# A change to a kernel

A Trainium2 kernel in Tile for eight cores. Each change is traced through the code before it is run; then its result is given, and at the end why.

## The inputs

From the reference program:

~~~python
D_MODEL = 1024
BATCH = 1
SEQ = 512
DEPTH = 2
N_META = 16
EPS = 1e-6
NEG_INF = -1e30
N_A_LAYERS = DEPTH // 2
N_B_LAYERS = DEPTH - N_A_LAYERS
SSM_EXPAND = 2
D_INNER = SSM_EXPAND * D_MODEL
SSM_HEADDIM = 64
SSM_HEADS = D_INNER // SSM_HEADDIM
SSM_GROUPS = 8
SSM_HPG = SSM_HEADS // SSM_GROUPS
SSM_STATE = 128
SSM_CONV = 4
SSM_CHUNK = 256
CONV_DIM = D_INNER + 2 * SSM_GROUPS * SSM_STATE
IN_PROJ_DIM = D_INNER + CONV_DIM + SSM_HEADS
DIFF_HEADS = 8
DIFF_HEAD_DIM = D_MODEL // DIFF_HEADS // 2
DIFF_VDIM = 2 * DIFF_HEAD_DIM
Q_BLOCK = 128
REL_BUCKETS = 32
REL_MAX_DIST = 128
FFN_HIDDEN = (((8 * D_MODEL + 2) // 3) + 255) // 256 * 256
kernel_name = "yoco_mamba2_diffattn_hybrid"
~~~

## The kernel

This version passes the check below.

~~~python
import math
import numpy as np
import concourse.bass as bass
from concourse import mybir
BF = mybir.dt.bfloat16
F16 = mybir.dt.float16
F32 = mybir.dt.float32
ACT = mybir.ActivationFunctionType
ALU = mybir.AluOpType
AX = mybir.AxisListType
L = 528
EPS = 1e-6
CB = [0, 96, 184, 272, 400, 528]
TB = [0, 16, 144, 272, 400, 528]
HB = [0, 272, 528]
HID = [(0, 128), (128, 128), (256, 96)]
LAMBDA_INIT = 0.8 - 0.6 * math.exp(-0.3)
DBG = None
def input_shard_spec():
    X = ("core_a", "core_b", "hbm")
    return {
        "ssm_out_w": (None, None, X),
        "w_q": (None, None, X),
        "w_o": (None, None, X),
        "ffn_w_down": (None, None, X),
        "rel_bias": (None, X),
        "ssm_d": (None, X),
        "ssm_a_log": (None, X),
        "ssm_dt_bias": (None, X),
        "ssm_norm_w": (None, X),
        "final_norm_w": (X,),
    }
def _bucket_onehot():
    oh = np.zeros((33, 383), np.float32)
    for m in range(383):
        n = 255 - m
        if n < 0:
            oh[32, m] = -1e30
            continue
        if n < 16:
            b = n
        else:
            v = np.float32(math.log(np.float32(n) / np.float32(16))) / np.float32(math.log(8.0))
            b = min(16 + int(np.float32(v * np.float32(16))), 31)
        oh[b, m] += 1.0
        oh[31, m] -= 1.0
    return oh
def kernel(tc, ins, outs):
    from contextlib import ExitStack
    import ml_dtypes
    nc = tc.nc
    out = outs[0]
    bf16 = ml_dtypes.bfloat16
    with ExitStack() as es:
        _body(nc, tc, ins, out, es, bf16)
def _body(nc, tc, ins, out, es, bf16):
    cst = es.enter_context(tc.tile_pool(name="cst", bufs=1))
    tmp = es.enter_context(tc.tile_pool(name="tmp", bufs=2))
    psp = es.enter_context(tc.tile_pool(name="psp", bufs=1, space=bass.MemoryType.PSUM))
    drp = es.enter_context(tc.tile_pool(name="drp", bufs=1, space=bass.MemoryType.DRAM))
    V, S, G, T, SP = nc.vector, nc.scalar, nc.gpsimd, nc.tensor, nc.sync
    def sb(shape, dt, name, tag=None):
        return cst.tile(shape, dt, name=name, tag=tag or name)
    def tp(shape, dt, name, bufs=2):
        return tmp.tile(shape, dt, name=name, tag=name, bufs=bufs)
    def mmps(name="mm", dt=F32, shape=(128, 512)):
        return psp.tile(list(shape), dt, name=name, tag="mm", bufs=3)
    def lgps(name="lg", dt=F32, shape=(128, 512)):
        return psp.tile(list(shape), dt, name=name, tag="lg", bufs=3)
    def tpps(name="tp", dt=F32, shape=(128, 512)):
        return psp.tile(list(shape), dt, name=name, tag="tp", bufs=2)
    k = np.arange(128)
    cmat = np.concatenate(
        [
            np.eye(128),
            (k[:, None] > k[None, :]).astype(np.float32),
            (k[:, None] <= k[None, :]).astype(np.float32),
            np.ones((128, 128)),
        ],
        axis=1,
    ).astype(bf16)
    cm_d = nc.inline_tensor(cmat, name="cmat_c")
    oh_d = nc.inline_tensor(_bucket_onehot().astype(bf16), name="ohc_c")
    cm = sb([128, 512], BF, "cm")
    id16 = sb([128, 128], F16, "id16")
    ident, strict, tri, ones = (cm[:, i * 128 : (i + 1) * 128] for i in range(4))
    pid = SP.partition_id()
    x, meta = ins["x"], ins["meta_tokens"]
    xt = sb([128, 5, 1024], BF, "xt", "ovl_b")
    SP.dma_start(out=cm[:], in_=cm_d[:, :])
    SP.dma_start(out=xt[0:16, 0, :], in_=meta[:, :])
    SP.dma_start(out=xt[16:96, 0, :], in_=x[0, 0:80, :])
    win = sb([128, 8, 772], BF, "win", "ovl_a")
    inw = ins["ssm_in_w"][0]
    def ld_in(dst0, n, src):
        SP.dma_start(
            out=win[:, :, dst0 : dst0 + n],
            in_=inw[:, bass.ds(src, n)].rearrange("(k p) n -> p k n", p=128),
        )
    NR = 50
    prow = sb([NR, 128], BF, "prow")
    R_CW, R_CB, R_SN, R_N00, R_N01, R_N10, R_KV, R_N11, R_FN, R_SL = 0, 16, 20, 22, 30, 31, 39, 47, 48, 49
    nw = ins["norm_w"]
    r8 = lambda ap: ap.rearrange("(r c) -> r c", c=128)
    S.dma_start(out=prow[R_N00 : R_N00 + 8, :], in_=r8(nw[0, 0, :]))
    for c in range(1, 3):
        S.dma_start(out=xt[0 : CB[c + 1] - CB[c], c, :], in_=x[0, CB[c] - 16 : CB[c + 1] - 16, :])
    ld_in(256, 256, 2048 + pid * 256)
    cw = ins["ssm_conv_w"][0]
    cbi = ins["ssm_conv_b"][0:1]
    for j in range(4):
        src = pid * 256 + j * 128 if j < 2 else 2048 + (j - 2) * 1024 + pid * 128
        SP.dma_start(out=prow[R_CW + 4 * j : R_CW + 4 * j + 4, :], in_=cw[:, bass.ds(src, 128)])
        SP.dma_start(out=prow[R_CB + j : R_CB + j + 1, :], in_=cbi[:, bass.ds(src, 128)])
    S.dma_start(out=prow[R_SN : R_SN + 2, :], in_=r8(ins["ssm_norm_w"][0, :]))
    S.dma_start(out=prow[R_N10 : R_N10 + 8, :], in_=r8(nw[1, 0, :]))
    S.dma_start(out=prow[R_KV : R_KV + 8, :], in_=r8(ins["kv_norm_w"][:]))
    S.dma_start(out=prow[R_FN : R_FN + 1, :], in_=r8(ins["final_norm_w"][:]))
    S.dma_start(out=prow[R_SL : R_SL + 1, :], in_=ins["subln_w"][0:1, :])
    SP.dma_start(out=prow[R_N01 : R_N01 + 1, :], in_=nw[0, 1:2, bass.ds(pid * 128, 128)])
    SP.dma_start(out=prow[R_N11 : R_N11 + 1, :], in_=nw[1, 1:2, bass.ds(pid * 128, 128)])
    small = sb([128, 12], BF, "small")
    for i, nme in enumerate(("ssm_dt_bias", "ssm_a_log", "ssm_d")):
        S.dma_start(out=small[:, 4 * i : 4 * i + 4], in_=ins[nme][0:1, :].partition_broadcast(128))
    ld_in(512, 128, 4096 + pid * 128)
    ld_in(640, 128, 5120 + pid * 128)
    ld_in(768, 4, 6144 + pid * 4)
    for c in range(3, 5):
        SP.dma_start(out=xt[0:128, c, :], in_=x[0, CB[c] - 16 : CB[c + 1] - 16, :])
    ld_in(0, 256, pid * 256)
    xo = sb([128, 5, 128], BF, "xo")
    SP.dma_start(out=xo[0:16, 0, :], in_=meta[:, bass.ds(pid * 128, 128)])
    SP.dma_start(out=xo[:, 1:5, :], in_=x[0, :, bass.ds(pid * 128, 128)].rearrange("(t p) n -> p t n", p=128))
    wout = sb([128, 16, 128], BF, "wout")
    SP.dma_start(out=wout[:], in_=ins["ssm_out_w"][0].rearrange("(k p) n -> p k n", p=128))
    wgu, wdn = [], []
    def ld_ffn(l):
        g = sb([128, 8, 704], BF, f"wgu{l}", "ovl_a" if l else None)
        for i in range(2):
            SP.dma_start(
                out=g[:, :, i * 352 : i * 352 + 352],
                in_=ins["ffn_w_gu"][l][:, bass.ds(i * 2816 + pid * 352, 352)].rearrange("(k p) n -> p k n", p=128),
            )
        d = sb([128, 8, 3, 128], BF, f"wdn{l}", "ovl_b" if l else None)
        wd = ins["ffn_w_down"][l].rearrange("(r q) n -> r q n", q=352)
        for t, (o, n) in enumerate(HID):
            SP.dma_start(out=d[0:n, :, t, :], in_=wd[:, o : o + n, :].rearrange("r p n -> p r n"))
        wgu.append(g)
        wdn.append(d)
    ld_ffn(0)
    wq = sb([128, 8, 128], F16, "wq")
    wkv = sb([128, 8, 256], F16, "wkv")
    wo = sb([128, 8, 128], BF, "wo")
    SP.dma_start(out=wq[:].bitcast(BF), in_=ins["w_q"][0].rearrange("(k p) n -> p k n", p=128))
    for i in range(2):
        SP.dma_start(
            out=wkv[:, :, i * 128 : i * 128 + 128].bitcast(BF),
            in_=ins["w_kv"][:, bass.ds(i * 1024 + pid * 128, 128)].rearrange("(k p) n -> p k n", p=128),
        )
    lamv = sb([128, 4, 64], BF, "lamv")
    for i, nme in enumerate(("lam_q1", "lam_k1", "lam_q2", "lam_k2")):
        SP.dma_start(out=lamv[:, i, :], in_=ins[nme][0:1, :].partition_broadcast(128))
    oh = sb([33, 383], BF, "oh")
    tab = sb([33, 1], BF, "tab")
    SP.dma_start(out=oh[:], in_=oh_d[:, :])
    SP.dma_start(out=tab[0:32, :], in_=ins["rel_bias"][:, :])
    SP.dma_start(out=wo[:], in_=ins["w_o"][0].rearrange("(k p) n -> p k n", p=128))
    V.tensor_copy(out=id16[:], in_=ident)
    mhalf = sb([128, 8], F32, "mhalf")
    V.memset(mhalf[:], -0.5)
    V.memset(tab[32:33, :], 1.0)
    def rstd_of(ss, kk, n, name):
        t = tp([128, 8], F32, "rst")
        V.tensor_scalar(out=t[:, :kk], in0=ss, scalar1=1.0 / n, scalar2=EPS, op0=ALU.mult, op1=ALU.add)
        r = tp([128, 8], F32, name, bufs=3)
        G.tensor_tensor(out=r[:, :kk], in0=t[:, :kk], in1=mhalf[:, :kk], op=ALU.pow)
        return r
    def bcast(r, tiles, ps):
        for i, Q, off in tiles:
            dg = tp([128, 128], F16, "dgb", bufs=4)
            V.tensor_scalar(out=dg[:Q, :Q], in0=id16[:Q, :Q], scalar1=r[:Q, i : i + 1], scalar2=None, op0=ALU.mult)
            T.matmul(ps[:, off : off + Q], ones[:Q, :], dg[:Q, :Q], start=True, stop=True)
    NS = 48
    outs_bufs = []
    def gbuf(shape, dt, name):
        t = sb(shape, dt, name)
        outs_bufs.append(t)
        return t
    Yb = [gbuf([128, 8, 2 * (CB[c + 1] - CB[c])], F16, f"Yb{c}") for c in range(5)]
    HN = [272, 256]
    Hb = [[gbuf([128, 8, HN[h]], F16, f"Hb{s}{h}") for h in range(2)] for s in range(2)]
    Hb += [[Hb[s][h][:, :, 0:256] for h in range(2)] for s in range(2)]
    Sb = [[gbuf([128, 8, 3], F32, f"Sb{s}{h}") for h in range(2)] for s in range(4)]
    Fb = [[[gbuf([HID[t][1], 8, HN[h]], F16, f"Fb{h}{t}") for t in range(3)] for h in range(2)]]
    Fb.append(Fb[0])
    Ob = [Yb[3], Yb[4]]
    cc = es.enter_context(
        tc.collective(replica_groups=[list(range(8))], shared_outs=[t[:] for t in outs_bufs], sems=NS)
    )
    semi = iter(cc.sems)
    def ag(dst, src):
        s = next(semi)
        cc.remote_dma_broadcast_einops(dst, src, remote_sem=s, repeat="R p f -> S p R f")
        cc.wait_inc(s, 16, acquire=[dst])
    prm = sb([128, NR], F32, "prm")
    pps = tpps("prmps", BF, (128, 1024))
    T.transpose(pps[:, :NR], prow[:, :], ident[:NR, :NR])
    V.tensor_copy(out=prm[:], in_=pps[:, :NR])
    hcb = sb([128, 4], F32, "hcb")
    V.tensor_scalar(out=hcb[:], in0=prm[:, R_CB : R_CB + 4], scalar1=0.5, scalar2=None, op0=ALU.mult)
    uT = sb([128, 8, L], F16, "uT")
    ss0 = sb([128, 5], F32, "ss0")
    V.memset(ss0[:], 0.0)
    for c in range(5):
        Q = CB[c + 1] - CB[c]
        pt = mmps("xT", BF, (128, 1024))
        for kk in range(8):
            T.transpose(pt[:, kk * 128 : kk * 128 + Q], xt[:Q, c, kk * 128 : kk * 128 + 128], ident[:Q, :Q])
        jk = tp([128, 1024], BF, "jk", bufs=1)
        S.activation(out=jk[:Q, :], in_=xt[:Q, c, :], func=ACT.Square, accum_out=ss0[:Q, c : c + 1])
        V.tensor_tensor(
            out=uT[:, :, CB[c] : CB[c + 1]],
            in0=pt[:].rearrange("p (k q) -> p k q", k=8)[:, :, :Q],
            in1=prm[:, R_N00 : R_N00 + 8].unsqueeze(2).to_broadcast([128, 8, Q]),
            op=ALU.mult,
        )
    rs0 = sb([128, 5], F32, "rs0")
    t0 = tp([128, 8], F32, "rst")
    V.tensor_scalar(out=t0[:, :5], in0=ss0[:], scalar1=1.0 / 1024, scalar2=EPS, op0=ALU.mult, op1=ALU.add)
    G.tensor_tensor(out=rs0[:], in0=t0[:, :5], in1=mhalf[:, :5], op=ALU.pow)
    rb0 = []
    for h in range(2):
        ps = tpps("rb0ps")
        cs = (0, 1, 2) if h == 0 else (3, 4)
        bcast(rs0, [(c, CB[c + 1] - CB[c], CB[c] - HB[h]) for c in cs], ps)
        rb = sb([128, HN[h]], F16, f"rb0{h}")
        S.activation(out=rb[:], in_=ps[:, : HN[h]], func=ACT.Copy)
        rb0.append(rb)
    dtx = sb([128, 5, 4], F32, "dtx")
    V.memset(dtx[:], 0.0)
    dps = tpps("dtps")
    for c in range(5):
        Q = CB[c + 1] - CB[c]
        for kk in range(8):
            T.matmul(
                dps[:Q, 4 * c : 4 * c + 4], uT[:, kk, CB[c] : CB[c + 1]], win[:, kk, 768:772], start=kk == 0, stop=kk == 7
            )
    for c in range(5):
        Q = CB[c + 1] - CB[c]
        V.scalar_tensor_tensor(
            out=dtx[:Q, c, :], in0=dps[:Q, 4 * c : 4 * c + 4], scalar=rs0[:Q, c : c + 1], in1=small[:Q, 0:4],
            op0=ALU.mult, op1=ALU.add,
        )
    nab = sb([128, 5, 4], F32, "nab")
    V.tensor_scalar(out=nab[:], in0=dtx[:], scalar1=-1.0, scalar2=None, op0=ALU.mult)
    V.tensor_tensor(out=nab[:], in0=dtx[:], in1=nab[:], op=ALU.min)
    S.activation(out=nab[:], in_=nab[:], func=ACT.Exp)
    lnb = sb([128, 5, 4], F32, "lnb")
    S.activation(out=lnb[:], in_=nab[:], func=ACT.Ln, bias=1.0)
    dt = sb([128, 5, 4], F32, "dt")
    V.scalar_tensor_tensor(out=dt[:], in0=dtx[:], scalar=0.0, in1=lnb[:], op0=ALU.max, op1=ALU.add)
    negA = sb([128, 4], F32, "negA")
    S.activation(out=negA[:], in_=small[:, 4:8], func=ACT.Exp)
    V.tensor_scalar(out=negA[:], in0=negA[:], scalar1=-1.0, scalar2=None, op0=ALU.mult)
    dA = sb([128, 5, 4], F32, "dA")
    V.tensor_tensor(out=dA[:], in0=dt[:], in1=negA[:].unsqueeze(1).to_broadcast([128, 5, 4]), op=ALU.mult)
    dAb = sb([128, 5, 4], F16, "dAb")
    V.tensor_copy(out=dAb[:], in_=dA[:])
    dgc = sb([128, 16, 128], BF, "dgc")
    for i in range(16):
        V.tensor_scalar(out=dgc[:, i, :], in0=ident, scalar1=prm[:, R_CW + i : R_CW + i + 1], scalar2=None, op0=ALU.mult)
    dcol = sb([128, 2], F32, "dcol")
    for j in range(2):
        V.tensor_copy(out=dcol[0:64, j : j + 1], in_=small[0:64, 8 + 2 * j : 9 + 2 * j])
        V.tensor_copy(out=dcol[64:128, j : j + 1], in_=small[64:128, 9 + 2 * j : 10 + 2 * j])
    ddg = sb([128, 2, 128], BF, "ddg")
    for j in range(2):
        V.tensor_scalar(out=ddg[:, j, :], in0=ident, scalar1=dcol[:, j : j + 1], scalar2=None, op0=ALU.mult)
    hown = sb([128, L], F32, "hown")
    def load_hown():
        pt = tpps("xoT", BF, (128, 1024))
        for t in range(5):
            Q = TB[t + 1] - TB[t]
            T.transpose(pt[:, TB[t] : TB[t + 1]], xo[:Q, t, :], ident[:Q, :Q])
        V.tensor_copy(out=hown[:], in_=pt[:, :L])
    def fold_qkv():
        G.tensor_tensor(
            out=wq[:], in0=wq[:].bitcast(BF), in1=prm[:, R_N10 : R_N10 + 8].unsqueeze(2).to_broadcast([128, 8, 128]), op=ALU.mult
        )
        G.tensor_tensor(
            out=wkv[:], in0=wkv[:].bitcast(BF), in1=prm[:, R_KV : R_KV + 8].unsqueeze(2).to_broadcast([128, 8, 256]), op=ALU.mult
        )
    lam = sb([128, 1], F32, "lam")
    Tb = sb([128, 2, 256], BF, "Tb")
    def setup_attn():
        lt = sb([128, 2, 64], F32, "lt")
        ls = sb([128, 2], F32, "ls")
        for i in range(2):
            V.tensor_tensor(out=lt[:, i, :], in0=lamv[:, 2 * i, :], in1=lamv[:, 2 * i + 1, :], op=ALU.mult)
        V.tensor_reduce(out=ls[:], in_=lt[:], axis=AX.X, op=ALU.add)
        S.activation(out=ls[:], in_=ls[:], func=ACT.Exp)
        V.tensor_tensor(out=lam[:], in0=ls[:, 1:2], in1=ls[:, 0:1], op=ALU.subtract)
        V.tensor_scalar(out=lam[:], in0=lam[:], scalar1=LAMBDA_INIT, scalar2=None, op0=ALU.subtract)
        fps = lgps("fps")
        T.matmul(fps[:, :383], tab[:].to_broadcast([33, 128]), oh[:], start=True, stop=True)
        f32t = sb([128, 383], F32, "f32t")
        V.tensor_copy(out=f32t[:], in_=fps[:, :383])
        fhl = sb([128, 2, 383], BF, "fhl")
        V.tensor_copy(out=fhl[:, 0, :], in_=f32t[:])
        V.tensor_tensor(out=fhl[:, 1, :], in0=f32t[:], in1=fhl[:, 0, :], op=ALU.subtract)
        sk = drp.tile([2, 128, 385], BF, name="sk")
        base = sk[:]
        wr = bass.AP(tensor=base.tensor, offset=base.offset, ap=[[385, 128], [128 * 385, 2], [1, 383]])
        rd = bass.AP(tensor=base.tensor, offset=base.offset + 127, ap=[[384, 128], [128 * 385, 2], [1, 256]])
        SP.dma_start(out=wr, in_=fhl[:])
        SP.dma_start(out=Tb[:], in_=rd)
    xpre = sb([128, 4, 3 + L], F16, "xpre")
    V.memset(xpre[:, :, 0:3], 0.0)
    xbc = sb([128, 4, L], F16, "xbc")
    sz = sb([128, 2, L], F16, "sz")
    def in_proj(h):
        n0, n1 = HB[h], HB[h + 1]
        n = n1 - n0
        for m in (0, 1, 2, 3, 4, 5):
            col = 256 + m * 128 if m < 4 else (m - 4) * 128
            ps = mmps()
            for kk in range(8):
                T.matmul(ps[:, :n], win[:, kk, col : col + 128], uT[:, kk, n0:n1], start=kk == 0, stop=kk == 7)
            if m < 4:
                V.tensor_tensor(out=xpre[:, m, 3 + n0 : 3 + n1], in0=ps[:, :n], in1=rb0[h][:], op=ALU.mult)
                cp = mmps("cv")
                for q in range(4):
                    T.matmul(
                        cp[:, :n], dgc[:, m * 4 + q, :], xpre[:, m, n0 + q : n1 + q], start=q == 0, stop=q == 3
                    )
                u = tp([128, 272], F32, "cu")
                th = tp([128, 272], F32, "cth")
                S.activation(out=u[:, :n], in_=cp[:, :n], func=ACT.Identity, scale=0.5, bias=hcb[:, m : m + 1])
                S.activation(out=th[:, :n], in_=cp[:, :n], func=ACT.Tanh, scale=0.5, bias=hcb[:, m : m + 1])
                V.scalar_tensor_tensor(
                    out=xbc[:, m, n0:n1], in0=th[:, :n], scalar=1.0, in1=u[:, :n], op0=ALU.add, op1=ALU.mult
                )
            else:
                z = tp([128, 272], F32, "cu")
                th = tp([128, 272], F32, "cth")
                V.tensor_tensor(out=z[:, :n], in0=ps[:, :n], in1=rb0[h][:], op=ALU.mult)
                S.activation(out=th[:, :n], in_=z[:, :n], func=ACT.Tanh, scale=0.5)
                V.scalar_tensor_tensor(
                    out=sz[:, m - 4, n0:n1], in0=th[:, :n], scalar=1.0, in1=z[:, :n], op0=ALU.add, op1=ALU.mult
                )
    st = sb([128, 256], F32, "st")
    stb = sb([128, 256], F16, "stb")
    def ssd(c):
        t0, t1 = CB[c], CB[c + 1]
        Q = t1 - t0
        tps = tpps("ssdT", F16, (128, 1024))
        for j in range(3):
            T.transpose(tps[:Q, j * 128 : j * 128 + 128], xbc[:, j, t0:t1], id16[:])
        R = tp([128, 4, 128], F16, "R")
        for hh in range(4):
            V.tensor_scalar(
                out=R[:Q, hh, :Q], in0=tri[:Q, :Q], scalar1=dA[:Q, c, hh : hh + 1], scalar2=None, op0=ALU.mult
            )
        seg = lgps("seg").rearrange("p (a b) -> p a b", a=4)
        T.matmul(seg[:Q, :, :Q], strict[:Q, :Q], R[:Q, :, :Q], start=True, stop=True)
        sm = tpps("cbps")
        T.matmul(sm[:Q, :Q], xbc[:, 2, t0:t1], xbc[:, 3, t0:t1], start=True, stop=True)
        T.matmul(sm[:Q, 128:132], strict[:Q, :Q], dAb[:Q, c, :], start=True, stop=True)
        Ls = tp([128, 4, 128], F16, "Ls")
        S.activation(out=Ls[:Q, :, :Q], in_=seg[:Q, :, :Q], func=ACT.Exp)
        cbm = tp([128, 128], F16, "cbm")
        V.tensor_tensor(out=cbm[:Q, :Q], in0=sm[:Q, :Q], in1=tri[:Q, :Q], op=ALU.mult)
        W = tp([128, 4, 128], F16, "W")
        V.tensor_tensor(
            out=W[:Q, :, :Q], in0=Ls[:Q, :, :Q], in1=cbm[:Q, :Q].unsqueeze(1).to_broadcast([Q, 4, Q]), op=ALU.mult
        )
        dend = tp([128, 4], F32, "dend")
        S.activation(out=dend[:Q, :], in_=sm[:Q, 128:132], func=ACT.Exp)
        xdt = tp([128, 4, 64], F16, "xdt")
        V.tensor_tensor(
            out=xdt[:Q],
            in0=tps[:Q, 0:256].rearrange("p (a b) -> p a b", a=4),
            in1=dt[:Q, c, :].unsqueeze(2).to_broadcast([Q, 4, 64]),
            op=ALU.mult,
        )
        yps = lgps("yps")[:, 0:256].rearrange("p (a b) -> p a b", a=2)
        if c > 0:
            acs = lgps("acs").rearrange("p (a b) -> p a b", a=4)
            T.matmul(acs[:, :, :Q], ones[:Q, :], R[:Q, :, :Q], start=True, stop=True)
            Ee = tp([128, 4, 128], F16, "Ee")
            S.activation(out=Ee[:, :, :Q], in_=acs[:, :, :Q], func=ACT.Exp)
            if c < 4:
                el = tp([128, 4], F32, "el")
                S.activation(out=el[:].unsqueeze(2), in_=acs[:, :, Q - 1 : Q], func=ACT.Exp)
            Cp = tp([128, 4, 128], F16, "Cp")
            V.tensor_tensor(
                out=Cp[:, :, :Q], in0=Ee[:, :, :Q], in1=xbc[:, 3, t0:t1].unsqueeze(1).to_broadcast([128, 4, Q]), op=ALU.mult
            )
        for j in range(2):
            T.matmul(yps[:, j, :Q], ddg[:, j, :], xbc[:, j, t0:t1], start=True, stop=False)
            for hh in (2 * j, 2 * j + 1):
                p0 = (hh % 2) * 64
                if c > 0:
                    T.matmul(
                        yps[p0 : p0 + 64, j, :Q], stb[:, hh * 64 : hh * 64 + 64], Cp[:, hh, :Q], start=False, stop=False
                    )
                T.matmul(yps[p0 : p0 + 64, j, :Q], xdt[:Q, hh, :], W[:Q, hh, :Q], start=False, stop=True)
        if c < 4:
            bt = tp([128, 128], F16, "bt")
            S.activation(out=bt[:Q, :], in_=tps[:Q, 256:384], func=ACT.Copy)
            xw = tp([128, 4, 64], F16, "xw")
            V.tensor_tensor(
                out=xw[:Q], in0=xdt[:Q], in1=dend[:Q, :].unsqueeze(2).to_broadcast([Q, 4, 64]), op=ALU.mult
            )
            sps = tpps("sps")
            T.matmul(sps[:, :256], bt[:Q, :], xw[:Q].rearrange("p a b -> p (a b)"), start=True, stop=True)
            if c == 0:
                V.tensor_copy(out=st[:], in_=sps[:, :256])
            else:
                for hh in range(4):
                    V.scalar_tensor_tensor(
                        out=st[:, hh * 64 : hh * 64 + 64], in0=st[:, hh * 64 : hh * 64 + 64], scalar=el[:, hh : hh + 1],
                        in1=sps[:, hh * 64 : hh * 64 + 64], op0=ALU.mult, op1=ALU.add,
                    )
            V.tensor_copy(out=stb[:], in_=st[:])
        yg = tp([128, 2, 128], F32, "yg")
        V.scalar_tensor_tensor(
            out=yg[:, :, :Q], in0=yps[:, :, :Q], scalar=0.5, in1=sz[:, :, t0:t1], op0=ALU.mult, op1=ALU.mult
        )
        sq = tp([128, 2, 128], BF, "ysq")
        S.activation(out=sq[:, :, :Q], in_=yg[:, :, :Q], func=ACT.Square)
        rp = tpps("yrp")
        for j in range(2):
            T.matmul(rp[:Q, 256:257], sq[:, j, :Q], ones[:, 0:1], start=j == 0, stop=j == 1)
        t = tp([128, 1], F32, "yt")
        V.tensor_scalar(out=t[:Q], in0=rp[:Q, 256:257], scalar1=1.0 / 256, scalar2=EPS, op0=ALU.mult, op1=ALU.add)
        r = tp([128, 1], F32, "yr")
        G.tensor_tensor(out=r[:Q], in0=t[:Q], in1=mhalf[:Q, 0:1], op=ALU.pow)
        bcast(r, [(0, Q, 0)], rp)
        yn = sb([128, 2, Q], F16, f"yn{c}")
        for j in range(2):
            V.scalar_tensor_tensor(
                out=yn[:, j, :], in0=yg[:, j, :Q], scalar=prm[:, R_SN + j : R_SN + j + 1], in1=rp[:, :Q],
                op0=ALU.mult, op1=ALU.mult,
            )
        ag(Yb[c][:], yn[:].rearrange("p a b -> p (a b)"))
    def send_h(s, h, n0, n1, wcol):
        n = n1 - n0
        hs = sb([128, n], BF if s == 3 else F16, f"hs{s}{h}", f"hs{s % 2}{h}")
        if wcol is None:
            S.activation(out=hs[:], in_=hown[:, n0:n1], func=ACT.Copy)
        else:
            S.activation(out=hs[:], in_=hown[:, n0:n1], func=ACT.Copy, scale=prm[:, wcol : wcol + 1])
        ag(Hb[s][h][:].bitcast(BF) if s == 3 else Hb[s][h][:], hs[:])
        sq = tp([128, 272], BF, "hsq")
        S.activation(out=sq[:, :n], in_=hown[:, n0:n1], func=ACT.Square)
        sps = tpps("hst")
        ss = sb([128, 3], F32, f"ss{s}{h}")
        V.memset(ss[:], 0.0)
        tl = [t for t in range(5) if TB[t] >= n0 and TB[t + 1] <= n1]
        full = [i for i, t in enumerate(tl) if TB[t + 1] - TB[t] == 128]
        for i, t in enumerate(tl):
            Q = TB[t + 1] - TB[t]
            T.matmul(sps[:Q, i : i + 1], sq[:, TB[t] - n0 : TB[t + 1] - n0], ones[:, 0:1], start=True, stop=True)
        if len(full) < len(tl):
            V.tensor_copy(out=ss[:16, 0:1], in_=sps[:16, 0:1])
        V.tensor_copy(out=ss[:, full[0] : full[-1] + 1], in_=sps[:, full[0] : full[-1] + 1])
        ag(Sb[s][h][:], ss[:])
        return [(i, TB[t + 1] - TB[t], TB[t] - n0) for i, t in enumerate(tl)]
    def stats(s, h):
        tot = tp([128, 3], F32, "tot")
        V.tensor_reduce(out=tot[:], in_=Sb[s][h][:].rearrange("p r t -> p t r"), axis=AX.X, op=ALU.add)
        return rstd_of(tot[:], 3, 1024, "rsh")
    def rb_of(r, tiles, n):
        ps = tpps("rbps")
        bcast(r, tiles, ps)
        rb = tp([128, 272], F16, "rbh", bufs=3)
        S.activation(out=rb[:, :n], in_=ps[:, :n], func=ACT.Copy)
        return rb
    def mix_out(h):
        n0, n1 = HB[h], HB[h + 1]
        ps = mmps()
        for c in (0, 1, 2) if h == 0 else (3, 4):
            Q = CB[c + 1] - CB[c]
            o = CB[c] - n0
            yb = Yb[c][:].rearrange("p r (j q) -> p r j q", j=2)
            for i in range(16):
                T.matmul(ps[:, o : o + Q], wout[:, i, :], yb[:, i // 2, i % 2, :], start=i == 0, stop=i == 15)
        V.tensor_tensor(out=hown[:, n0:n1], in0=ps[:, : n1 - n0], in1=hown[:, n0:n1], op=ALU.add)
        return send_h(0, h, n0, n1, R_N01)
    def ffn_gu(l, s, h, tiles, n):
        hb = Hb[s][h]
        r = stats(s, h)
        rb = None
        for t, (o, w) in enumerate(HID):
            gp = mmps()
            for kk in range(8):
                T.matmul(gp[:w, :n], wgu[l][:, kk, o : o + w], hb[:, kk, :], start=kk == 0, stop=kk == 7)
            if rb is None:
                rb = rb_of(r, tiles, n)
            vp = mmps()
            for kk in range(8):
                T.matmul(vp[:w, :n], wgu[l][:, kk, 352 + o : 352 + o + w], hb[:, kk, :], start=kk == 0, stop=kk == 7)
            g = tp([128, 272], F32, "fg")
            th = tp([128, 272], F32, "fth")
            V.tensor_tensor(out=g[:w, :n], in0=gp[:w, :n], in1=rb[:w, :n], op=ALU.mult)
            S.activation(out=th[:w, :n], in_=g[:w, :n], func=ACT.Tanh, scale=0.5)
            g2 = tp([128, 272], F32, "fg2")
            G.tensor_tensor(out=g2[:w, :n], in0=g[:w, :n], in1=rb[:w, :n], op=ALU.mult)
            s2 = tp([128, 272], F32, "fs")
            V.scalar_tensor_tensor(
                out=s2[:w, :n], in0=th[:w, :n], scalar=1.0, in1=g2[:w, :n], op0=ALU.add, op1=ALU.mult
            )
            hd = sb([w, n], F16, f"hd{l}{h}{t}", f"hd{h}{t}")
            V.scalar_tensor_tensor(
                out=hd[:], in0=vp[:w, :n], scalar=0.5, in1=s2[:w, :n], op0=ALU.mult, op1=ALU.mult
            )
            dst = Fb[l][h][t][:, :, 0:n] if n == HN[h] else Fb[l][h][t][:, :, 0:n]
            ag(dst, hd[:])
    def ffn_down(l, h, n0, n1):
        n = n1 - n0
        ps = mmps()
        i = 0
        for t, (o, w) in enumerate(HID):
            for r in range(8):
                T.matmul(ps[:, :n], wdn[l][:w, r, t, :], Fb[l][h][t][:, r, 0:n], start=i == 0, stop=i == 23)
                i += 1
        V.tensor_tensor(out=hown[:, n0:n1], in0=ps[:, :n], in1=hown[:, n0:n1], op=ALU.add)
    qT = sb([128, 512], F16, "qT")
    kT = sb([128, L], F16, "kT")
    vt = sb([128, 5, 128], F16, "vt")
    def qkv(h, tiles):
        n0, n1 = HB[h], HB[h + 1]
        n = n1 - n0
        qo = 16 if h == 0 else 0
        hb = Hb[1][h]
        r = stats(1, h)
        kp = mmps()
        for kk in range(8):
            T.matmul(kp[:, :n], wkv[:, kk, 0:128], hb[:, kk, :], start=kk == 0, stop=kk == 7)
        rb = rb_of(r, tiles, n)
        qp = mmps()
        for kk in range(8):
            T.matmul(qp[:, :256], wq[:, kk, :], hb[:, kk, qo:n], start=kk == 0, stop=kk == 7)
        V.tensor_tensor(out=kT[:, n0:n1], in0=kp[:, :n], in1=rb[:, :n], op=ALU.mult)
        V.scalar_tensor_tensor(
            out=qT[:, h * 256 : h * 256 + 256], in0=qp[:, :256], scalar=0.125, in1=rb[:, qo:n], op0=ALU.mult, op1=ALU.mult
        )
        vp = mmps()
        for i, Q, off in tiles:
            for kk in range(8):
                T.matmul(
                    vp[:Q, i * 128 : i * 128 + 128], hb[:, kk, off : off + Q], wkv[:, kk, 128:256], start=kk == 0, stop=kk == 7
                )
        for i, Q, off in tiles:
            gi = i if h == 0 else i + 3
            S.activation(
                out=vt[:Q, gi, :], in_=vp[:Q, i * 128 : i * 128 + 128], func=ACT.Copy, scale=r[:Q, i : i + 1]
            )
    oS = [sb([128, 256], F16, f"oS{h}") for h in range(2)]
    def attn(i):
        q0 = 16 + 128 * i
        kn = q0 + 128
        segs = [(0, min(272, kn))] + ([(272, kn)] if kn > 272 else [])
        ns = len(segs)
        mx = tp([128, 2, 2], F32, "mx")
        lg = {}
        for c in range(2):
            p = slice(c * 64, c * 64 + 64)
            for si, (a, b) in enumerate(segs):
                ps = lgps()
                lg[c, si] = ps
                ta, tb = max(a, q0 - 128), min(b, kn)
                hasT = tb > ta
                T.matmul(ps[:, : b - a], qT[p, i * 128 : i * 128 + 128], kT[p, a:b], start=True, stop=not hasT)
                if hasT:
                    j0 = ta - (q0 - 128)
                    for hl in range(2):
                        T.matmul(
                            ps[:, ta - a : tb - a], ident, Tb[:, hl, j0 : j0 + tb - ta], start=False, stop=hl == 1
                        )
                V.tensor_reduce(out=mx[:, c, si : si + 1], in_=ps[:, : b - a], axis=AX.X, op=ALU.max)
            nm = tp([128, 1], F32, "nm", bufs=4)
            V.tensor_reduce(out=nm[:], in_=mx[:, c, 0:ns], axis=AX.X, op=ALU.max, negate=True)
            if c == 0:
                pb = tp([128, 2, L], F16, "pb")
                sm = tp([128, 2, 2], F32, "smx")
            for si, (a, b) in enumerate(segs):
                S.activation(
                    out=pb[:, c, a:b], in_=lg[c, si][:, : b - a], func=ACT.Exp, bias=nm[:], accum_out=sm[:, c, si : si + 1]
                )
        rs = tp([128, 2], F32, "rsx")
        if ns == 2:
            V.tensor_tensor(out=rs[:], in0=sm[:, :, 0], in1=sm[:, :, 1], op=ALU.add)
            V.reciprocal(out=rs[:], in_=rs[:])
        else:
            V.reciprocal(out=rs[:], in_=sm[:, :, 0])
        V.tensor_tensor(out=rs[:, 1:2], in0=rs[:, 1:2], in1=lam[:], op=ALU.mult)
        dg = tp([128, 2, 128], F16, "dga")
        for c in range(2):
            V.tensor_scalar(out=dg[:, c, :], in0=id16[:], scalar1=rs[:, c : c + 1], scalar2=None, op0=ALU.mult)
        nb = i + 2
        aT = tp([128, 5, 128], F16, "aT")
        for g0 in range(0, nb, 4):
            ps = lgps("aTp")
            for b in range(g0, min(nb, g0 + 4)):
                Q = TB[b + 1] - TB[b]
                for c in range(2):
                    T.matmul(
                        ps[:Q, (b - g0) * 128 : (b - g0) * 128 + 128], pb[:, c, TB[b] : TB[b + 1]], dg[:, c, :],
                        start=c == 0, stop=c == 1,
                    )
            lo = g0
            if g0 == 0:
                V.tensor_copy(out=aT[:16, 0, :], in_=ps[:16, 0:128])
                lo = 1
            hi = min(nb, g0 + 4)
            if hi > lo:
                V.tensor_copy(
                    out=aT[:, lo:hi, :],
                    in_=ps[:, (lo - g0) * 128 : (hi - g0) * 128].rearrange("p (a b) -> p a b", b=128),
                )
        op = tpps("ops")
        for b in range(nb):
            Q = TB[b + 1] - TB[b]
            T.matmul(op[:, 0:128], aT[:Q, b, :], vt[:Q, b, :], start=b == 0, stop=b == nb - 1)
        jo = tp([128, 128], BF, "jo")
        so = tp([128, 1], F32, "so")
        S.activation(out=jo[:], in_=op[:, 0:128], func=ACT.Square, accum_out=so[:])
        ob = tp([128, 128], F16, "ob")
        V.tensor_copy(out=ob[:], in_=op[:, 0:128])
        r = rstd_of(so[:], 1, 128, "rso")
        dgo = tp([128, 128], F16, "dgo")
        V.tensor_scalar(out=dgo[:], in0=id16[:], scalar1=r[:, 0:1], scalar2=None, op0=ALU.mult)
        T.matmul(op[:, 128:256], ob[:], dgo[:], start=True, stop=True)
        h, o = i // 2, (i % 2) * 128
        S.activation(out=oS[h][:, o : o + 128], in_=op[:, 128:256], func=ACT.Copy, scale=slw[:])
        if i % 2 == 1:
            ag(Ob[h][:], oS[h][:])
    slw = sb([128, 1], F32, "slw")
    V.tensor_scalar(out=slw[:], in0=prm[:, R_SL : R_SL + 1], scalar1=1.0 - LAMBDA_INIT, scalar2=None, op0=ALU.mult)
    def o_proj(h):
        n0, n1 = 16 + 256 * h, 272 + 256 * h
        ps = mmps()
        for r in range(8):
            T.matmul(ps[:, :256], wo[:, r, :], Ob[h][:, r, :], start=r == 0, stop=r == 7)
        V.tensor_tensor(out=hown[:, n0:n1], in0=ps[:, :256], in1=hown[:, n0:n1], op=ALU.add)
        return send_h(2, h, n0, n1, R_N11)
    def final(h, tiles):
        r = stats(3, h)
        for i, Q, off in tiles:
            ps = mmps("fin", BF, (128, 1024))
            for kk in range(8):
                T.transpose(ps[:, kk * 128 : kk * 128 + 128], Hb[3][h][:, kk, off : off + 128].bitcast(BF), ident)
            ot = tp([128, 1024], BF, "ot")
            S.activation(out=ot[:, 0:512], in_=ps[:, 0:512], func=ACT.Copy, scale=r[:, i : i + 1])
            V.tensor_scalar(
                out=ot[:, 512:1024], in0=ps[:, 512:1024], scalar1=r[:, i : i + 1], scalar2=None, op0=ALU.mult
            )
            o = h * 256 + off
            SP.dma_start(out=out[0, o : o + 128, :], in_=ot[:])
    HQ = [(16, 272), (272, 528)]
    in_proj(0)
    ssd(0)
    ssd(1)
    ssd(2)
    in_proj(1)
    load_hown()
    ld_ffn(1)
    ta = mix_out(0)
    ssd(3)
    ssd(4)
    ffn_gu(0, 0, 0, ta, 272)
    tb = mix_out(1)
    ffn_down(0, 0, 0, 272)
    ta = send_h(1, 0, 0, 272, None)
    fold_qkv()
    setup_attn()
    ffn_gu(0, 0, 1, tb, 256)
    qkv(0, ta)
    ffn_down(0, 1, 272, 528)
    tb = send_h(1, 1, 272, 528, None)
    attn(0)
    attn(1)
    qkv(1, tb)
    ta = o_proj(0)
    attn(2)
    attn(3)
    ffn_gu(1, 2, 0, ta, 256)
    tb = o_proj(1)
    ffn_down(1, 0, *HQ[0])
    ta = send_h(3, 0, *HQ[0], R_FN)
    ffn_gu(1, 2, 1, tb, 256)
    final(0, ta)
    ffn_down(1, 1, *HQ[1])
    tb = send_h(3, 1, *HQ[1], R_FN)
    final(1, tb)
~~~

## The check

Each version is built for the chip and then run in the instruction-level simulator with its race detector on. The run must end, and the outputs must be finite and agree with the reference within bounds. A version can fail by a data race, a semaphore race, a deadlock, NaN or inf, wrong values, a read of memory that it has not written, or a refusal by the build. The simulator fills memory that was never written with NaN and refuses most reads of bytes that still belong to an earlier tile. Tile gives a tile its slot at its first write; tiles of one tag take their slots in the order in which the code first writes them, while other ready work may be reordered; a deadlock over slots is found when the kernel is built.

## Change 1, to the kernel above

~~~diff
--- before.py
+++ after.py
@@ -87,9 +87,6 @@
     pid = SP.partition_id()
     x, meta = ins["x"], ins["meta_tokens"]
     xt = sb([128, 5, 1024], BF, "xt", "ovl_b")
-    SP.dma_start(out=cm[:], in_=cm_d[:, :])
-    SP.dma_start(out=xt[0:16, 0, :], in_=meta[:, :])
-    SP.dma_start(out=xt[16:96, 0, :], in_=x[0, 0:80, :])
     win = sb([128, 8, 772], BF, "win", "ovl_a")
     inw = ins["ssm_in_w"][0]
     def ld_in(dst0, n, src):
@@ -97,36 +94,44 @@
             out=win[:, :, dst0 : dst0 + n],
             in_=inw[:, bass.ds(src, n)].rearrange("(k p) n -> p k n", p=128),
         )
-    NR = 50
+    NR = 42
+    prow0 = sb([8, 128], BF, "prow0")
     prow = sb([NR, 128], BF, "prow")
-    R_CW, R_CB, R_SN, R_N00, R_N01, R_N10, R_KV, R_N11, R_FN, R_SL = 0, 16, 20, 22, 30, 31, 39, 47, 48, 49
+    R_CW, R_CB, R_SN, R_N01, R_N11, R_FN, R_SL, R_N10, R_KV = 0, 16, 20, 22, 23, 24, 25, 26, 34
     nw = ins["norm_w"]
     r8 = lambda ap: ap.rearrange("(r c) -> r c", c=128)
-    S.dma_start(out=prow[R_N00 : R_N00 + 8, :], in_=r8(nw[0, 0, :]))
-    for c in range(1, 3):
-        S.dma_start(out=xt[0 : CB[c + 1] - CB[c], c, :], in_=x[0, CB[c] - 16 : CB[c + 1] - 16, :])
+    SP.dma_start(out=xt[16:96, 0, :], in_=x[0, 0:80, :])
+    S.dma_start(out=cm[:], in_=cm_d[:, :])
+    S.dma_start(out=xt[0:16, 0, :], in_=meta[:, :])
+    SP.dma_start(out=xt[0:88, 1:3, :], in_=x[0, 80:256, :].rearrange("(c p) d -> p c d", p=88))
+    S.dma_start(out=prow0[:], in_=r8(nw[0, 0, :]))
     ld_in(256, 256, 2048 + pid * 256)
-    cw = ins["ssm_conv_w"][0]
-    cbi = ins["ssm_conv_b"][0:1]
-    for j in range(4):
-        src = pid * 256 + j * 128 if j < 2 else 2048 + (j - 2) * 1024 + pid * 128
-        SP.dma_start(out=prow[R_CW + 4 * j : R_CW + 4 * j + 4, :], in_=cw[:, bass.ds(src, 128)])
-        SP.dma_start(out=prow[R_CB + j : R_CB + j + 1, :], in_=cbi[:, bass.ds(src, 128)])
-    S.dma_start(out=prow[R_SN : R_SN + 2, :], in_=r8(ins["ssm_norm_w"][0, :]))
-    S.dma_start(out=prow[R_N10 : R_N10 + 8, :], in_=r8(nw[1, 0, :]))
-    S.dma_start(out=prow[R_KV : R_KV + 8, :], in_=r8(ins["kv_norm_w"][:]))
-    S.dma_start(out=prow[R_FN : R_FN + 1, :], in_=r8(ins["final_norm_w"][:]))
-    S.dma_start(out=prow[R_SL : R_SL + 1, :], in_=ins["subln_w"][0:1, :])
-    SP.dma_start(out=prow[R_N01 : R_N01 + 1, :], in_=nw[0, 1:2, bass.ds(pid * 128, 128)])
-    SP.dma_start(out=prow[R_N11 : R_N11 + 1, :], in_=nw[1, 1:2, bass.ds(pid * 128, 128)])
+    ld_in(768, 4, 6144 + pid * 4)
+    SP.dma_start(out=xt[0:128, 3:5, :], in_=x[0, 256:512, :].rearrange("(c p) d -> p c d", p=128))
     small = sb([128, 12], BF, "small")
     for i, nme in enumerate(("ssm_dt_bias", "ssm_a_log", "ssm_d")):
         S.dma_start(out=small[:, 4 * i : 4 * i + 4], in_=ins[nme][0:1, :].partition_broadcast(128))
+    cw = ins["ssm_conv_w"][0]
+    cbi = ins["ssm_conv_b"][0]
+    for j in range(4):
+        src = pid * 256 + j * 128 if j < 2 else 2048 + (j - 2) * 1024 + pid * 128
+        if j < 2:
+            SP.dma_start(out=prow[4 * j : 4 * j + 4, :], in_=cw[:, bass.ds(src, 128)])
+    SP.dma_start(out=prow[R_CB : R_CB + 2, :], in_=r8(cbi[bass.ds(pid * 256, 256)]))
     ld_in(512, 128, 4096 + pid * 128)
     ld_in(640, 128, 5120 + pid * 128)
-    ld_in(768, 4, 6144 + pid * 4)
-    for c in range(3, 5):
-        SP.dma_start(out=xt[0:128, c, :], in_=x[0, CB[c] - 16 : CB[c + 1] - 16, :])
+    for j in range(2, 4):
+        src = 2048 + (j - 2) * 1024 + pid * 128
+        SP.dma_start(out=prow[4 * j : 4 * j + 4, :], in_=cw[:, bass.ds(src, 128)])
+    SP.dma_start(
+        out=prow[R_CB + 2 : R_CB + 4, :], in_=cbi[2048:4096].rearrange("(j c) -> j c", j=2)[:, bass.ds(pid * 128, 128)]
+    )
+    SP.dma_start(out=prow[R_N01 : R_N01 + 2, :], in_=nw[:, 1, bass.ds(pid * 128, 128)])
+    S.dma_start(out=prow[R_SN : R_SN + 2, :], in_=r8(ins["ssm_norm_w"][0, :]))
+    S.dma_start(out=prow[R_FN : R_FN + 1, :], in_=r8(ins["final_norm_w"][:]))
+    S.dma_start(out=prow[R_SL : R_SL + 1, :], in_=ins["subln_w"][0:1, :])
+    S.dma_start(out=prow[R_N10 : R_N10 + 8, :], in_=r8(nw[1, 0, :]))
+    S.dma_start(out=prow[R_KV : R_KV + 8, :], in_=r8(ins["kv_norm_w"][:]))
     ld_in(0, 256, pid * 256)
     xo = sb([128, 5, 128], BF, "xo")
     SP.dma_start(out=xo[0:16, 0, :], in_=meta[:, bass.ds(pid * 128, 128)])
@@ -202,40 +207,55 @@
         s = next(semi)
         cc.remote_dma_broadcast_einops(dst, src, remote_sem=s, repeat="R p f -> S p R f")
         cc.wait_inc(s, 16, acquire=[dst])
-    prm = sb([128, NR], F32, "prm")
-    pps = tpps("prmps", BF, (128, 1024))
-    T.transpose(pps[:, :NR], prow[:, :], ident[:NR, :NR])
-    V.tensor_copy(out=prm[:], in_=pps[:, :NR])
-    hcb = sb([128, 4], F32, "hcb")
-    V.tensor_scalar(out=hcb[:], in0=prm[:, R_CB : R_CB + 4], scalar1=0.5, scalar2=None, op0=ALU.mult)
+    prm0 = sb([128, 8], F32, "prm0")
+    pps = tpps("prmps0", BF, (128, 1024))
+    T.transpose(pps[:, :8], prow0[:, :], ident[:8, :8])
+    V.tensor_copy(out=prm0[:], in_=pps[:, :8])
     uT = sb([128, 8, L], F16, "uT")
     ss0 = sb([128, 5], F32, "ss0")
-    V.memset(ss0[:], 0.0)
     for c in range(5):
         Q = CB[c + 1] - CB[c]
-        pt = mmps("xT", BF, (128, 1024))
-        for kk in range(8):
-            T.transpose(pt[:, kk * 128 : kk * 128 + Q], xt[:Q, c, kk * 128 : kk * 128 + 128], ident[:Q, :Q])
         jk = tp([128, 1024], BF, "jk", bufs=1)
         S.activation(out=jk[:Q, :], in_=xt[:Q, c, :], func=ACT.Square, accum_out=ss0[:Q, c : c + 1])
+        t0 = tp([128, 1], F32, "rst0")
+        V.tensor_scalar(
+            out=t0[:Q], in0=ss0[:Q, c : c + 1], scalar1=1.0 / 1024, scalar2=EPS, op0=ALU.mult, op1=ALU.add
+        )
+        r0 = tp([128, 1], F32, "rs0")
+        G.tensor_tensor(out=r0[:Q], in0=t0[:Q], in1=mhalf[:Q, 0:1], op=ALU.pow)
+        xn = tp([128, 1024], F16, "xn")
+        V.tensor_scalar(out=xn[:Q, :], in0=xt[:Q, c, :], scalar1=r0[:Q], scalar2=None, op0=ALU.mult)
+        pt = mmps("xT", F16, (128, 1024))
+        for kk in range(8):
+            T.transpose(pt[:, kk * 128 : kk * 128 + Q], xn[:Q, kk * 128 : kk * 128 + 128], id16[:Q, :Q])
         V.tensor_tensor(
             out=uT[:, :, CB[c] : CB[c + 1]],
             in0=pt[:].rearrange("p (k q) -> p k q", k=8)[:, :, :Q],
-            in1=prm[:, R_N00 : R_N00 + 8].unsqueeze(2).to_broadcast([128, 8, Q]),
+            in1=prm0[:].unsqueeze(2).to_broadcast([128, 8, Q]),
             op=ALU.mult,
         )
-    rs0 = sb([128, 5], F32, "rs0")
-    t0 = tp([128, 8], F32, "rst")
-    V.tensor_scalar(out=t0[:, :5], in0=ss0[:], scalar1=1.0 / 1024, scalar2=EPS, op0=ALU.mult, op1=ALU.add)
-    G.tensor_tensor(out=rs0[:], in0=t0[:, :5], in1=mhalf[:, :5], op=ALU.pow)
-    rb0 = []
-    for h in range(2):
-        ps = tpps("rb0ps")
-        cs = (0, 1, 2) if h == 0 else (3, 4)
-        bcast(rs0, [(c, CB[c + 1] - CB[c], CB[c] - HB[h]) for c in cs], ps)
-        rb = sb([128, HN[h]], F16, f"rb0{h}")
-        S.activation(out=rb[:], in_=ps[:, : HN[h]], func=ACT.Copy)
-        rb0.append(rb)
+    prm = sb([128, NR], F32, "prm")
+    hcb = sb([128, 4], F32, "hcb")
+    dgc = sb([128, 16, 128], BF, "dgc")
+    slw = sb([128, 1], F32, "slw")
+    nwb = sb([128, 2, 128], F16, "nwb")
+    def params():
+        pps = tpps("prmps", BF, (128, 1024))
+        T.transpose(pps[:, :NR], prow[:, :], ident[:NR, :NR])
+        V.tensor_copy(out=prm[:], in_=pps[:, :NR])
+        V.tensor_scalar(out=hcb[:], in0=prm[:, R_CB : R_CB + 4], scalar1=0.5, scalar2=None, op0=ALU.mult)
+        for i in range(16):
+            V.tensor_scalar(
+                out=dgc[:, i, :], in0=ident, scalar1=prm[:, R_CW + i : R_CW + i + 1], scalar2=None, op0=ALU.mult
+            )
+    def params2():
+        V.tensor_scalar(out=slw[:], in0=prm[:, R_SL : R_SL + 1], scalar1=1.0 - LAMBDA_INIT, scalar2=None, op0=ALU.mult)
+        nps = tpps("nwps")
+        for j in range(2):
+            dg = tp([128, 128], BF, "dgn")
+            V.tensor_scalar(out=dg[:], in0=ident, scalar1=prm[:, R_SN + j : R_SN + j + 1], scalar2=None, op0=ALU.mult)
+            T.matmul(nps[:, j * 128 : j * 128 + 128], ones, dg[:], start=True, stop=True)
+        V.tensor_copy(out=nwb[:].rearrange("p a b -> p (a b)"), in_=nps[:, :256])
     dtx = sb([128, 5, 4], F32, "dtx")
     V.memset(dtx[:], 0.0)
     dps = tpps("dtps")
@@ -247,10 +267,7 @@
             )
     for c in range(5):
         Q = CB[c + 1] - CB[c]
-        V.scalar_tensor_tensor(
-            out=dtx[:Q, c, :], in0=dps[:Q, 4 * c : 4 * c + 4], scalar=rs0[:Q, c : c + 1], in1=small[:Q, 0:4],
-            op0=ALU.mult, op1=ALU.add,
-        )
+        V.tensor_tensor(out=dtx[:Q, c, :], in0=dps[:Q, 4 * c : 4 * c + 4], in1=small[:Q, 0:4], op=ALU.add)
     nab = sb([128, 5, 4], F32, "nab")
     V.tensor_scalar(out=nab[:], in0=dtx[:], scalar1=-1.0, scalar2=None, op0=ALU.mult)
     V.tensor_tensor(out=nab[:], in0=dtx[:], in1=nab[:], op=ALU.min)
@@ -266,9 +283,7 @@
     V.tensor_tensor(out=dA[:], in0=dt[:], in1=negA[:].unsqueeze(1).to_broadcast([128, 5, 4]), op=ALU.mult)
     dAb = sb([128, 5, 4], F16, "dAb")
     V.tensor_copy(out=dAb[:], in_=dA[:])
-    dgc = sb([128, 16, 128], BF, "dgc")
-    for i in range(16):
-        V.tensor_scalar(out=dgc[:, i, :], in0=ident, scalar1=prm[:, R_CW + i : R_CW + i + 1], scalar2=None, op0=ALU.mult)
+    params()
     dcol = sb([128, 2], F32, "dcol")
     for j in range(2):
         V.tensor_copy(out=dcol[0:64, j : j + 1], in_=small[0:64, 8 + 2 * j : 9 + 2 * j])
@@ -284,10 +299,10 @@
             T.transpose(pt[:, TB[t] : TB[t + 1]], xo[:Q, t, :], ident[:Q, :Q])
         V.tensor_copy(out=hown[:], in_=pt[:, :L])
     def fold_qkv():
-        G.tensor_tensor(
+        V.tensor_tensor(
             out=wq[:], in0=wq[:].bitcast(BF), in1=prm[:, R_N10 : R_N10 + 8].unsqueeze(2).to_broadcast([128, 8, 128]), op=ALU.mult
         )
-        G.tensor_tensor(
+        V.tensor_tensor(
             out=wkv[:], in0=wkv[:].bitcast(BF), in1=prm[:, R_KV : R_KV + 8].unsqueeze(2).to_broadcast([128, 8, 256]), op=ALU.mult
         )
     lam = sb([128, 1], F32, "lam")
@@ -327,7 +342,7 @@
             for kk in range(8):
                 T.matmul(ps[:, :n], win[:, kk, col : col + 128], uT[:, kk, n0:n1], start=kk == 0, stop=kk == 7)
             if m < 4:
-                V.tensor_tensor(out=xpre[:, m, 3 + n0 : 3 + n1], in0=ps[:, :n], in1=rb0[h][:], op=ALU.mult)
+                S.activation(out=xpre[:, m, 3 + n0 : 3 + n1], in_=ps[:, :n], func=ACT.Copy)
                 cp = mmps("cv")
                 for q in range(4):
                     T.matmul(
@@ -341,12 +356,10 @@
                     out=xbc[:, m, n0:n1], in0=th[:, :n], scalar=1.0, in1=u[:, :n], op0=ALU.add, op1=ALU.mult
                 )
             else:
-                z = tp([128, 272], F32, "cu")
                 th = tp([128, 272], F32, "cth")
-                V.tensor_tensor(out=z[:, :n], in0=ps[:, :n], in1=rb0[h][:], op=ALU.mult)
-                S.activation(out=th[:, :n], in_=z[:, :n], func=ACT.Tanh, scale=0.5)
+                S.activation(out=th[:, :n], in_=ps[:, :n], func=ACT.Tanh, scale=0.5)
                 V.scalar_tensor_tensor(
-                    out=sz[:, m - 4, n0:n1], in0=th[:, :n], scalar=1.0, in1=z[:, :n], op0=ALU.add, op1=ALU.mult
+                    out=sz[:, m - 4, n0:n1], in0=th[:, :n], scalar=1.0, in1=ps[:, :n], op0=ALU.add, op1=ALU.mult
                 )
     st = sb([128, 256], F32, "st")
     stb = sb([128, 256], F16, "stb")
@@ -417,12 +430,13 @@
             if c == 0:
                 V.tensor_copy(out=st[:], in_=sps[:, :256])
             else:
-                for hh in range(4):
-                    V.scalar_tensor_tensor(
-                        out=st[:, hh * 64 : hh * 64 + 64], in0=st[:, hh * 64 : hh * 64 + 64], scalar=el[:, hh : hh + 1],
-                        in1=sps[:, hh * 64 : hh * 64 + 64], op0=ALU.mult, op1=ALU.add,
-                    )
-            V.tensor_copy(out=stb[:], in_=st[:])
+                sd = tp([128, 4, 64], F32, "sd")
+                G.tensor_tensor(
+                    out=sd[:], in0=st[:].rearrange("p (a b) -> p a b", a=4),
+                    in1=el[:].unsqueeze(2).to_broadcast([128, 4, 64]), op=ALU.mult,
+                )
+                V.tensor_tensor(out=st[:], in0=sps[:, :256], in1=sd[:].rearrange("p a b -> p (a b)"), op=ALU.add)
+            S.activation(out=stb[:], in_=st[:], func=ACT.Copy)
         yg = tp([128, 2, 128], F32, "yg")
         V.scalar_tensor_tensor(
             out=yg[:, :, :Q], in0=yps[:, :, :Q], scalar=0.5, in1=sz[:, :, t0:t1], op0=ALU.mult, op1=ALU.mult
@@ -436,13 +450,14 @@
         V.tensor_scalar(out=t[:Q], in0=rp[:Q, 256:257], scalar1=1.0 / 256, scalar2=EPS, op0=ALU.mult, op1=ALU.add)
         r = tp([128, 1], F32, "yr")
         G.tensor_tensor(out=r[:Q], in0=t[:Q], in1=mhalf[:Q, 0:1], op=ALU.pow)
-        bcast(r, [(0, Q, 0)], rp)
+        dg = tp([128, 128], F16, "dgb", bufs=4)
+        V.tensor_scalar(out=dg[:Q, :Q], in0=id16[:Q, :Q], scalar1=r[:Q, 0:1], scalar2=None, op0=ALU.mult)
+        for j in range(2):
+            T.matmul(rp[:, j * 128 : j * 128 + Q], nwb[:Q, j, :], dg[:Q, :Q], start=True, stop=True)
         yn = sb([128, 2, Q], F16, f"yn{c}")
-        for j in range(2):
-            V.scalar_tensor_tensor(
-                out=yn[:, j, :], in0=yg[:, j, :Q], scalar=prm[:, R_SN + j : R_SN + j + 1], in1=rp[:, :Q],
-                op0=ALU.mult, op1=ALU.mult,
-            )
+        V.tensor_tensor(
+            out=yn[:], in0=yg[:, :, :Q], in1=rp[:, 0:256].rearrange("p (j q) -> p j q", j=2)[:, :, :Q], op=ALU.mult
+        )
         ag(Yb[c][:], yn[:].rearrange("p a b -> p (a b)"))
     def send_h(s, h, n0, n1, wcol):
         n = n1 - n0
@@ -505,15 +520,15 @@
             th = tp([128, 272], F32, "fth")
             V.tensor_tensor(out=g[:w, :n], in0=gp[:w, :n], in1=rb[:w, :n], op=ALU.mult)
             S.activation(out=th[:w, :n], in_=g[:w, :n], func=ACT.Tanh, scale=0.5)
-            g2 = tp([128, 272], F32, "fg2")
-            G.tensor_tensor(out=g2[:w, :n], in0=g[:w, :n], in1=rb[:w, :n], op=ALU.mult)
-            s2 = tp([128, 272], F32, "fs")
+            s2 = tp([128, 272], F16, "fs")
             V.scalar_tensor_tensor(
-                out=s2[:w, :n], in0=th[:w, :n], scalar=1.0, in1=g2[:w, :n], op0=ALU.add, op1=ALU.mult
-            )
+                out=s2[:w, :n], in0=th[:w, :n], scalar=1.0, in1=g[:w, :n], op0=ALU.add, op1=ALU.mult
+            )
+            s3 = tp([128, 272], F16, "fs3")
+            V.tensor_tensor(out=s3[:w, :n], in0=s2[:w, :n], in1=rb[:w, :n], op=ALU.mult)
             hd = sb([w, n], F16, f"hd{l}{h}{t}", f"hd{h}{t}")
             V.scalar_tensor_tensor(
-                out=hd[:], in0=vp[:w, :n], scalar=0.5, in1=s2[:w, :n], op0=ALU.mult, op1=ALU.mult
+                out=hd[:], in0=vp[:w, :n], scalar=0.5, in1=s3[:w, :n], op0=ALU.mult, op1=ALU.mult
             )
             dst = Fb[l][h][t][:, :, 0:n] if n == HN[h] else Fb[l][h][t][:, :, 0:n]
             ag(dst, hd[:])
@@ -637,8 +652,6 @@
         S.activation(out=oS[h][:, o : o + 128], in_=op[:, 128:256], func=ACT.Copy, scale=slw[:])
         if i % 2 == 1:
             ag(Ob[h][:], oS[h][:])
-    slw = sb([128, 1], F32, "slw")
-    V.tensor_scalar(out=slw[:], in0=prm[:, R_SL : R_SL + 1], scalar1=1.0 - LAMBDA_INIT, scalar2=None, op0=ALU.mult)
     def o_proj(h):
         n0, n1 = 16 + 256 * h, 272 + 256 * h
         ps = mmps()
@@ -659,8 +672,10 @@
             )
             o = h * 256 + off
             SP.dma_start(out=out[0, o : o + 128, :], in_=ot[:])
+    es.enter_context(tc.manual_schedule(engines={mybir.EngineType.Pool}))
     HQ = [(16, 272), (272, 528)]
     in_proj(0)
+    params2()
     ssd(0)
     ssd(1)
     ssd(2)
~~~

### Trace

1. Hunks in order.
 - Loads: `cm`, `meta` and most parameter rows move between the SP and ACT queues. `xt` chunks 1-2 and 3-4 become one DMA each. `prow` shrinks to 42 rows with new indices, and `prow0` [8,128] is new.
 - Prologue: `prm0`, per-chunk `rst0`/`rs0`, `xn` [128,1024] F16 x2 and F16 transposes. `rb00`/`rb01` and the `ss0` memset go.
 - `params`, `params2`: `prm`, `hcb`, `dgc`, `slw`, `nwb`, tag `dgn`; PSUM tag `tp`.
 - `dtx` becomes a plain add. `fold_qkv` moves to VectorE.
 - `in_proj`: ACT Copy into `xpre`; `sz` reads PSUM directly.
 - `ssd`: `sd` on GpSimd, `stb` on ScalarE, `rp` filled by `nwb` matmuls.
 - `ffn_gu`: `fg2` goes, `fs` becomes F16, `fs3` is new.
 - `manual_schedule` for Pool.

2. Row map. CW is 0..15, CB 16..19, SN 20..21, N01 22, N11 23, FN 24, SL 25, N10 26..33, KV 34..41: 42 rows, each loaded. Is N11 filled? `prow[R_N01 : R_N01 + 2, :]` takes `nw[:, 1, ...]`, two layers, so row 23 is norm 1 of layer 1. The CB loads write 16..17 from the 256 inner channels, and 18..19 from `cbi[2048:4096]` split into two rows of 1024 at offset `pid*128`, i.e. 2048+pid*128 and 3072+pid*128, the old addresses.

3. `xt`. `x[0, 80:256]` has 176 rows = 2x88: c=1 starts at 80, c=2 at 168, equal to CB[1]-16 and CB[2]-16. `x[0, 256:512]` gives 256 and 384 for c=3,4. All reads stop at Q = 96, 88, 88, 128, 128, so the unwritten partitions of chunks 0..2 stay untouched.

4. Prologue values. Does `ss0` need its memset? Only `[:Q, c]` is read, and `accum_out` writes just that; `smx` in `attn` is likewise filled by `accum_out` with no memset and then read. `xn` = x·rstd in F16, transposed by `id16[:Q,:Q]` to an F16 PSUM tile of 2048 bytes, one bank. Each block has even length 96, 88 or 128 starting on 256 bytes, so the paired 2-byte transpose writes land in place. The multiply by `prm0` then gives a fully normalised `uT`, which accounts for the removed `rb0` and `rs0` factors in `dtx`, `xpre` and `sz`.

5. `tp` slots. The order is prmps0, dtps, prmps, then later tiles. `dps` is read by the five `dtx` adds before `params()` in code order; two slots suffice. `prm` is written in `params()` before `dgc` and `hcb` reach `in_proj`; `params2()` writes `nwb` and `slw` before `ssd(0)` and `attn`.

6. `rp` in `ssd`. `nps` = onesᵀ·diag(w), so each `nwb[q, j, p]` is w_j[p]. `rp[p, j*128+q]` = w_j[p]·r[q], as the old scalar times broadcast. `rp[:Q,256:257]` is consumed by `t` before r exists, so the later `start=True` clears no live accumulation. Columns 0..Q-1 and 128..128+Q-1 are exactly those read. The VectorE operand pair is `yg` (SBUF) and `rp` (PSUM): one PSUM input, legal.

7. State. At c=1, `sd` = st·el on GpSimd, with every operand in SBUF; then `st` = `sps` + `sd`, one PSUM input. c=0 uses the copy. c=4 skips the block. `stb` is rewritten after the `yps` matmuls that read it, and that write-after-read is tracked by Tile. Values equal the old form.

8. `ffn_gu`: (th+1)·g·rb·vp/2 is the same product. `s2` and `s3` in F16 hold normalised gates, so range is no concern. `fold_qkv` rewrites each 2-byte element at its own address, and as a `tensor_tensor` it has a second tensor input, so the 2-port mode that splits a tensor does not arise.

9. `manual_schedule` on Pool: can a fixed order block? Pool work kept in code order has every producer earlier in code, and each `ag` sends before its wait. No cycle follows from the printed lines; the implementation is not shown.

10. Space, since both pools stay open throughout and each tag holds bufs slots. Bytes per partition in `cst`, small tiles rounded to 32:
 - `prow` 256, `prow0` 256, `cm` 1024, `id16` 256, ovl_b 10240, ovl_a 12352: 24384.
 - `small` 32, `xo` 1280, `wout` 4096, `wgu0` 11264, `wdn0` 6144: 47200.
 - `wq` 2048, `wkv` 4096, `wo` 2048, `lamv` 512, `oh` 768, `tab` and `mhalf` 64: 56736.
 - `Yb` 16896, `Hb` 16896, `Sb` 768, `Fb` 25344: 116640.
 - `prm` 192, `prm0`, `hcb`, `ss0` 96, `uT` 8448, `dgc` 4096, `slw` 32, `nwb` 512: 130016.
 - dt group 576, `dcol` 32, `ddg` 512, `hown` 2112: 133248.
 - `lam` 32, `Tb` 1024, `lt` 512, `ls` 32, `f32t` 1536, `fhl` 1536: 137920.
 - `xpre` 4256, `xbc` 4224, `sz` 2112, `st` 1024, `stb` 512: 150048.
 - `yn` 2112, `hs` 2112, `ss` 256, `hd` 3168, `qT` 1024, `kT` 1056, `vt` 1280, `oS` 1024: 162080.

11. `tmp`, bufs included:
 - rst 64, rsh and rso 192, jk 2048, rst0 and rs0 128, xn 4096, dgb 1024, dgn 512: 8064.
 - cu and cth 4352, R/Ls/W/Ee/Cp 10240: 22656.
 - cbm 512, dend 64, xdt 1024, el 64, bt 512, xw 1024, sd 2048: 27904.
 - yg 2048, ysq 1024, yt and yr 128, hsq 1088, tot 64, rbh 1632: 33888.
 - fg and fth 4352, fs and fs3 2176: 40416.
 - mx 64, nm 128, pb 4224, smx and rsx 128, dga 1024, aT 2560, jo 512, so 64, ob and dgo 1024, ot 4096: 54240.
 The sum is 216320 bytes.

12. The Trainium skill's SBUF page gives 224 KiB active and about 208 KiB usable after the descriptor scratch: 212992. Resolving against the passing code: take off prow0 256, prm0 32, nwb 512, rst0/rs0 128, xn 4096, dgn 512, sd 2048, and add fg2 2176, rb0 1056, old rs0 32, wider prm 32. That gives 212032, which fits with 960 bytes spare. The new total is over by 3328, more than rounding can explain, and no tag was overlaid to pay for `xn` and `sd`.

13. Weighing. Data flow, indices, operand rules and orders all close. The one fault is space: the `tmp` and `cst` pools together are forecast to exceed the usable partition, met at build before anything runs. The remaining doubt is whether the scratch is reserved in full here, as no plain DMA is issued from GpSimd.

Verdict before the run: the build refuses it (chance of passing: 38 in 100).

### Result

The version was refused by the build.

~~~text
ValueError: Not enough space for pool "tmp" with 52.96875 kb per partition, max_allocated=0 in MemoryType.SB. There was 49.5625 kb per partition left
Pool allocated at kernel.py:58
~~~

## Trying a fix

Steps 10 to 13 found this fault. Step 11's 54240 bytes for `tmp` are exactly the message's 52.96875 kb; 49.5625 kb is 50752, so 3488 must go. `xn` and `ot`, each 4096 over two slots, are used at opposite ends of the kernel and can share one tag.

~~~diff
--- before.py
+++ after.py
@@ -224,5 +224,5 @@
         r0 = tp([128, 1], F32, "rs0")
         G.tensor_tensor(out=r0[:Q], in0=t0[:Q], in1=mhalf[:Q, 0:1], op=ALU.pow)
-        xn = tp([128, 1024], F16, "xn")
+        xn = tp([128, 1024], F16, "ot")
         V.tensor_scalar(out=xn[:Q, :], in0=xt[:Q, c, :], scalar1=r0[:Q], scalar2=None, op0=ALU.mult)
         pt = mmps("xT", F16, (128, 1024))
~~~

Both tiles take 2048 bytes per slot, so `tmp` falls by 4096 to 50144 bytes, 608 below the room left. All five `xn` tiles are written before the first `ot` in `final`, and their transposes are long past, so the shared tag adds no circular wait. The data flow is otherwise unchanged. The remaining risk is a second fault that the refusal hid, chiefly in the Pool order under `manual_schedule`. Chance of passing: 84 in 100.

The patched version passed the check.

The run confirms that sharing the `ot` tag brings `tmp` within the room left, and it shows no second fault behind the refusal; the patched version was not run on a chip. The patch cures the fault for the check. It keeps every part of the change and gives up only separate slots for `xn` and `ot`, whose uses lie far apart. Using `bufs=1` for both `xn` and `sd` instead would save only 3072 bytes, less than the 3488 needed.

## Why change 1 failed

The message gives the size of `tmp` and the room left; the rule behind them is that `cst` and `tmp` stay open together and each `tmp` tag holds `bufs` slots of its largest tile, so `tmp` has to fit in what `cst` and the reserve leave. The Trainium skill's SBUF page gives about 208 KiB usable, which is 160 bytes more than `cst` (162080 by recount) and the room left make together; what takes the 160 is not printed.

The change adds 7584 bytes and frees 3296. The new `fs3` and the halving of `fs`, 1088 each, cancel, so the growth is 4288. By the same count the kernel before the change had 800 bytes spare.

On a chip. The build refuses this version, so no program exists and nothing reaches a chip.

On a chip. The build refuses this version, so no program exists and nothing reaches a chip.

The trace in hindsight. The forecast was right. Steps 10 to 12 decided it. The `tmp` sum of step 11 agrees with the message to the byte, and the `cst` sum of 162080 recounts.

Step 12 is false in two figures that rest on 212992: "over by 3328" is 3488, and "960 bytes spare" is 800, since the message leaves 162080 + 50752 = 212832.

Step 13's doubt whether the scratch is reserved in full is settled: 16544 bytes of 224 KiB are withheld, 160 more than 16 KiB. Step 9 rested on an unseen implementation of `manual_schedule`; the refusal settles nothing there, while the patched version keeps that line and passed. Step 1 is false where it says that most parameter rows move between the SP and ACT queues: every parameter row keeps its queue, and what moves is `cm` and `meta` to ACT and `xt` chunks 1-2 to SP. The verdict does not rest on it. The trace named no second fault, and the patched version showed none.

To carry over. When a change adds tags or enlarges tiles in pools that are open at the same time, add every tag times its `bufs` in bytes against the room left, and look for tiles of equal size with separate lifetimes that could share a tag.
